# A change to a kernel

A Trainium2 kernel in Tile. Each change is traced through the code before it is run; then its result is given, and at the end why.

## The inputs

From the reference program:

~~~python
D_MODEL = 1024
BATCH = 1
SEQ = 256
DEPTH = 2
CHUNK = 64
CONV_CH = 512
CONV_K = 31
RET_HEADS = 4
RET_DK = 64
RET_DV = 128
RET_QK_W = RET_HEADS * RET_DK
RET_V_W = RET_HEADS * RET_DV
MIX_W = CONV_CH + RET_V_W
IN_W = 2 * CONV_CH + 2 * RET_QK_W + 2 * RET_V_W
ROPE_BASE = 10000.0
D_FF = 3584
N_EXPERTS = 8
TOP_K = 2
MOE_BLOCK = 256
N_DENSE = (DEPTH + 1) // 2
N_MOE = DEPTH // 2
ALPHA = (2.0 * DEPTH) ** 0.25
BETA = (8.0 * DEPTH) ** -0.25
LN_EPS = 1e-5
kernel_name = 'hybrid_conv_retention_moe_block'
_drawn_inputs = setup_inputs
def setup_inputs(seed: int = 0) -> dict:
    key = jax.random.key(seed)
    ks = jax.random.split(key, 20)
    def nrm(k, shape, scale):
        return jax.random.normal(k, shape, jnp.float32) * scale
    return {
        'x': nrm(ks[0], (BATCH, SEQ, D_MODEL), 1.0),
        'w_in': nrm(ks[1], (DEPTH, D_MODEL, IN_W), D_MODEL ** -0.5),
        'w_out': nrm(ks[2], (DEPTH, MIX_W, D_MODEL), BETA * MIX_W ** -0.5),
        'conv_w': nrm(ks[3], (DEPTH, CONV_K, CONV_CH), CONV_K ** -0.5),
        'conv_b': nrm(ks[4], (DEPTH, CONV_CH), 0.02),
        'conv_ln_g': 1.0 + nrm(ks[5], (DEPTH, CONV_CH), 0.02),
        'conv_ln_b': nrm(ks[6], (DEPTH, CONV_CH), 0.02),
        'ret_gn_g': 1.0 + nrm(ks[7], (DEPTH, RET_V_W), 0.02),
        'ln1_g': 1.0 + nrm(ks[8], (DEPTH, D_MODEL), 0.02),
        'ln1_b': nrm(ks[9], (DEPTH, D_MODEL), 0.02),
        'ln2_g': 1.0 + nrm(ks[10], (DEPTH, D_MODEL), 0.02),
        'ln2_b': nrm(ks[11], (DEPTH, D_MODEL), 0.02),
        'dense_w1': nrm(ks[12], (N_DENSE, D_MODEL, D_FF), D_MODEL ** -0.5),
        'dense_w3': nrm(ks[13], (N_DENSE, D_MODEL, D_FF), D_MODEL ** -0.5),
        'dense_w2': nrm(ks[14], (N_DENSE, D_FF, D_MODEL), BETA * D_FF ** -0.5),
        'moe_router': nrm(ks[15], (N_MOE, D_MODEL, N_EXPERTS), D_MODEL ** -0.5),
        'moe_w1': nrm(ks[16], (N_MOE, N_EXPERTS, D_MODEL, D_FF), D_MODEL ** -0.5),
        'moe_w3': nrm(ks[17], (N_MOE, N_EXPERTS, D_MODEL, D_FF), D_MODEL ** -0.5),
        'moe_w2': nrm(ks[18], (N_MOE, N_EXPERTS, D_FF, D_MODEL), BETA * D_FF ** -0.5),
    }
def setup_inputs(seed=0):
    import zlib
    import numpy as np
    out = dict(_drawn_inputs(seed))
    spreads = {}
    factors = {'conv_b': 3.884, 'conv_ln_g': 4.613, 'conv_ln_b': 5.503, 'ret_gn_g': 6.316}
    for name, (base, spread) in spreads.items():
        noise = np.random.default_rng([zlib.crc32(name.encode()), seed]).standard_normal(out[name].shape)
        drawn = base * np.exp(spread * noise) if base else spread * noise
        out[name] = __import__('jax').numpy.asarray(drawn.astype(out[name].dtype))
    for name, factor in factors.items():
        out[name] = (out[name] * factor).astype(out[name].dtype)
    return out
~~~

## The kernel

This version passes the check below. Lines that stand in the diff are not repeated here, as marked.

~~~python
import math
from contextlib import ExitStack
import numpy as np
import concourse.bass as bass
import concourse.tile as tile
from concourse import mybir
from concourse.bass import ds
from concourse._compat import with_exitstack
F32 = mybir.dt.float32
F32R = mybir.dt.float32r
BF = mybir.dt.bfloat16
I32 = mybir.dt.int32
AF = mybir.ActivationFunctionType
ALU = mybir.AluOpType
AX = mybir.AxisListType
D, S, DEPTH = 1024, 256, 2
CH, CK = 512, 31
H, DK, DV = 4, 64, 128
DFF, NE = 3584, 8
ALPHA = (2.0 * DEPTH) ** 0.25
EPS = 1e-5
KD = D // 128
NT = S // 128
PAD = CK - 1
NB = DFF // 512
MIXU = 14
# ... lines 27 to 82 stand in the diff
        ve = sm.tile(shape, F32, tag="ve", name="ve")
        v.tensor_scalar(ve, var, EPS, None, op0=ALU.add)
# ... lines 85 to 163 stand in the diff
                v.tensor_tensor(t2[:, :, s, :], pv[:, :, 1 - s, :],
                                rott[:, t, 1, 32 * s:32 * s + 32].unsqueeze(1).to_broadcast([128, 8, 32]), op=ALU.mult)
            o = qk[:, t, :].rearrange("p (g d) -> p g d", g=8)
# ... lines 167 to 196 stand in the diff
                    c0 = 256 if j else 128 * t
                    pe.matmul(p[:, h, :], PT[:, h, c0:c0 + 128], vt[:, j, 128 * h:128 * h + 128],
                              start=(j == 0), stop=(j == t), skip_group_check=True)
            st = sm.tile([128, H, 6], F32, tag="gst", name="gst")
            mv = sm.tile([128, H, 2], F32, tag="gmv", name="gmv")
            for h in range(H):
# ... lines 203 to 310 stand in the diff
    gp.iota(ie, pattern=[[0, NT], [1, NE]], base=-NE, channel_multiplier=0, allow_small_or_imprecise_dtypes=True)
    row = cst.tile([128, 128], F32, name="row")
    gp.iota(row, pattern=[[0, 128]], base=0, channel_multiplier=1, allow_small_or_imprecise_dtypes=True)
    tri = cst.tile([128, 128], BF, name="tri")
# ... lines 315 to 330 stand in the diff
        return a.unsqueeze(2).to_broadcast([128, NT, NE])
    def best(src, n):
        m = mo.tile([128, NT], F32, name=f"m{n}")
        v.tensor_reduce(m, src, axis=AX.X, op=ALU.max)
        q = mo.tile([128, NT, NE], F32, name=f"q{n}")
        v.tensor_tensor(q, src, bc(m), op=ALU.is_equal)
        v.tensor_tensor(q, q, ie, op=ALU.mult)
        i = mo.tile([128, NT], F32, name=f"i{n}")
        v.tensor_reduce(i, q, axis=AX.X, op=ALU.min)
        s = mo.tile([128, NT, NE], F32, name=f"s{n}")
        v.tensor_tensor(s, ie, bc(i), op=ALU.is_equal)
        return m, s
    m1, s1 = best(L, 1)
    L2 = mo.tile([128, NT, NE], F32, name="L2")
    v.scalar_tensor_tensor(L2, s1, -3.0e38, L, op0=ALU.mult, op1=ALU.add)
    m2, s2 = best(L2, 2)
    sel = mo.tile([128, NT, NE], F32, name="sel")
# ... lines 348 to 363 stand in the diff
    pe.matmul(pr[:, 1, :], ones, selb[:, 0, :], start=False, stop=True, skip_group_check=True)
    pe.matmul(pr[:, 2, :], ones, selb[:, 0, :], start=False, stop=False, skip_group_check=True)
    pe.matmul(pr[:, 2, :], ones, selb[:, 1, :], start=False, stop=True, skip_group_check=True)
    rk = mo.tile([128, NT, NE], F32, name="rk")
    v.scalar_tensor_tensor(rk, pr[:, 0:2, :], 1.0, sel, op0=ALU.add, op1=ALU.mult)
    v.tensor_scalar(rk, rk, -1.0, None, op0=ALU.add)
    cnt = mo.tile([128, 1], F32, name="cnt")
# ... lines 371 to 446 stand in the diff
        nonlocal ys
        if b == 0:
            ys = new_y()
        down(hT, [wm[e, 6 * b + 4], wm[e, 6 * b + 5]], ys, b == 0, b == NB - 1)
        if b == NB - 1:
            combine(ys, got[e][1], lambda t: gate[:, t, e:e + 1])
    for e in range(NE):
        for b in range(NB):
            if e % 2 == 1 and b == 3 and e + 1 < NE:
                fetch(e + 1)
            a = up([wm[e, 6 * b], wm[e, 6 * b + 1]], got[e][0])
            if todo:
                hT = turn(todo[2])
            cc = up([wm[e, 6 * b + 2], wm[e, 6 * b + 3]], got[e][0])
# ... lines 461 to 466 stand in the diff
        with tc.If(most > WIN):
            rk2 = mo.tile([128, NT, NE], F32, name="rk2")
            v.tensor_scalar(rk2, rk, -float(WIN), None, op0=ALU.add)
            with tc.For_i(0, NE, 1) as e:
                rc = mo.tile([128, NT, 2], F32, name="rc")
# ... lines 472 to 490 stand in the diff
    half = DK // 2
    inv = (10000.0 ** (-np.arange(half) / half)).astype(f)
    ang = (i.astype(f)[:, None] * inv[None, :]).astype(np.float64)
    cos, sin = np.cos(ang), np.sin(ang)
    rot = np.stack([np.concatenate([cos, cos], 1), np.concatenate([-sin, sin], 1)], 1)
    rot = rot.reshape(NT, 128, 2, DK).transpose(1, 0, 2, 3)
    mask = np.zeros((128, H, 384))
    for h in range(H):
        lg = math.log1p(-(2.0 ** (-5.0 - h)))
        m = np.exp(lg * np.abs(i[:, None] - i[None, :])) * (i[:, None] // 64 <= i[None, :] // 64) * DK ** -0.5
        mask[:, h, :256] = m[:128, :]
        mask[:, h, 256:] = m[128:, 128:]
    return rot.astype(f), mask.astype(f), np.eye(128, dtype=f)
def _rows(w, n):
    K, F = w.shape
    return w.reshape(K // 128 // n, n, 128, F).transpose(0, 2, 1, 3)
def _layout(inp):
    c = np.ascontiguousarray
    x = inp["x"].reshape(S, D)
    units = []
    for l in range(DEPTH):
        wi, wo = inp["w_in"][l], inp["w_out"][l]
        glu = wi[:, :2 * CH].reshape(KD, 128, 2, 4, 128).transpose(3, 1, 0, 2, 4)
        units += [glu.reshape(4, 128, 2048)]
        for g in range(3):
            units += [_rows(wi[:, 1024 + 512 * g:1536 + 512 * g], 4).reshape(2, 128, 2048)]
        units += [_rows(wo, 2).reshape(4, 128, 2048)]
    w1, w3, w2 = inp["dense_w1"][0], inp["dense_w3"][0], inp["dense_w2"][0]
    nf = DFF // 128
    a = np.stack([w1.reshape(KD, 128, nf, 128), w3.reshape(KD, 128, nf, 128)], 3)
    a = a.transpose(2, 1, 0, 3, 4).reshape(nf // 2, 2, 128, 2048)
    b = _rows(w2, 2).reshape(nf // 2, 1, 128, 2048)
    units += [np.concatenate([a, b], 1).reshape(nf // 2 * 3, 128, 2048)]
    ws = np.concatenate(units, 0)
    m1, m3, m2 = inp["moe_w1"][0], inp["moe_w3"][0], inp["moe_w2"][0]
    def cols(m):
        return m.reshape(NE, 2, 4, 128, NB, 512).transpose(0, 4, 1, 3, 2, 5).reshape(NE, NB, 2, 128, 2048)
    d = m2.reshape(NE, NB, 2, 2, 128, D).transpose(0, 1, 2, 4, 3, 5).reshape(NE, NB, 2, 128, 2048)
    wm = np.concatenate([cols(m1), cols(m3), d], 2).reshape(NE, FFU, 128, 2048)
    col = []
    for l in range(DEPTH):
        p = [inp["conv_w"][l].reshape(CK, 4, 128).transpose(2, 1, 0).reshape(128, 4 * CK)]
        for n in ("conv_b", "conv_ln_g", "conv_ln_b", "ret_gn_g"):
            p.append(inp[n][l].reshape(4, 128).T)
        col.append(np.concatenate(p, 1))
    col = np.stack(col, 1)
    lnp = np.stack([np.stack([inp[f"ln{i}_g"][l], inp[f"ln{i}_b"][l]]) for l in range(DEPTH) for i in (1, 2)])
    rot, mask, eye = _consts()
    return {
        "xT": c(x.T.reshape(KD, 128, S).transpose(1, 0, 2)),
        "x": c(x.reshape(NT, 128, D).transpose(1, 0, 2)),
        "ws": c(ws), "wm": c(wm), "cols": c(col), "lnp": c(lnp),
        "router": c(inp["moe_router"][0].reshape(KD, 128, NE).transpose(1, 0, 2)),
        "ident": eye, "rot": c(rot), "mask": c(mask),
    }
def kernel(**inputs):
    import concourse.bacc as _bacc
    import concourse.tile as _tile
    from concourse.bass_utils import run_bass_kernel_spmd as _run
    nc = _bacc.Bacc("TRN2", target_bir_lowering=False, num_devices=1)
    arrays, args = {}, []
    for name, a in _layout({k: np.asarray(a) for k, a in inputs.items()}).items():
        arrays[f"in_{name}_dram"] = a
        args.append(nc.dram_tensor(f"in_{name}_dram", a.shape, mybir.dt.from_np(a.dtype), kind="ExternalInput").ap())
    args.append(nc.dram_tensor("out_0_dram", (S, D), F32, kind="ExternalOutput").ap())
    with _tile.TileContext(nc) as tc:
        tile_hybrid(tc, *args)
    r = _run(nc, [arrays], core_ids=[0])
    return r.results[0]["out_0_dram"].reshape(1, S, D)
~~~

## The check

Each version is built for the chip and then run in the instruction-level simulator with its race detector on. The run must end, and the outputs must be finite and agree with the reference within bounds. A version can fail by a data race, a semaphore race, a deadlock, NaN or inf, wrong values, a read of memory that it has not written, or a refusal by the build. The simulator fills memory that was never written with NaN and refuses most reads of bytes that still belong to an earlier tile. Tile gives a tile its slot at its first write; tiles of one tag take their slots in the order in which the code first writes them, while other ready work may be reordered; a deadlock over slots is found when the kernel is built.

## Change 1, to the kernel above

~~~diff
--- before.py
+++ after.py
@@ -27,56 +27,73 @@
 FFU = 42
 WIN = 128
 GENERAL = True
+RAW1, RAW2, RAW3 = 6, 2, 2
+CONV_OFF = -400
+QK_NATIVE = True
+V_NATIVE = False
+POOL_GLU = 2
+LATE = 4
 C_CW, C_CB, C_CG, C_CBB, C_GN = 0, 124, 128, 132, 136
 NPC = 140
 @with_exitstack
 def tile_hybrid(ctx: ExitStack, tc, xT_in, x_in, ws, wm, cols, lnp, router, ident_in, rot, mask_in, out):
     nc = tc.nc
     v, sc, pe, gp = nc.vector, nc.scalar, nc.tensor, nc.gpsimd
+    A = slice(None)
     cst = ctx.enter_context(tc.tile_pool(name="cst", bufs=1))
+    raw = ctx.enter_context(tc.tile_pool(name="raw", bufs=RAW1))
+    spl = ctx.enter_context(tc.tile_pool(name="spl", bufs=4))
+    sm = ctx.enter_context(tc.tile_pool(name="sm", bufs=2))
     main = ctx.enter_context(tc.tile_pool(name="main", bufs=1))
-    raw = ctx.enter_context(tc.tile_pool(name="raw", bufs=5))
-    spl = ctx.enter_context(tc.tile_pool(name="spl", bufs=3))
-    sm = ctx.enter_context(tc.tile_pool(name="sm", bufs=2))
+    p1 = tc.alloc_tile_pool(name="p1", bufs=1, side="right")
+    pools = [raw] * RAW1
+    count = [0]
     def f32(ap):
         return ap.bitcast(F32)
-    def split(shape, src, pool, tag, bufs=None):
+    def tok(t):
+        return slice(128 * t, 128 * t + 128)
+    def half(h):
+        return slice(512 * h, 512 * h + 512)
+    def split(shape, src, pool, tag, bufs=None, eng=None):
         hi = pool.tile(shape, F32R, tag=tag + "h", name=tag + "h", bufs=bufs)
         lo = pool.tile(shape, F32R, tag=tag + "l", name=tag + "l", bufs=bufs)
         sc.copy(hi, src)
-        v.tensor_tensor(lo, src, f32(hi), op=ALU.subtract)
+        (eng or v).tensor_tensor(lo, src, f32(hi), op=ALU.subtract)
         return hi, lo
-    def unit(src):
-        r = raw.tile([128, 2048], F32, tag="raw", name="raw")
-        nc.sync.dma_start(r, src)
-        return split([128, 2048], r, spl, "w")
+    def load(src, parts=1):
+        pool = pools[count[0] % len(pools)]
+        count[0] += 1
+        r = pool.tile([128, 2048], F32, tag="raw", name="raw")
+        n = 2048 // parts
+        for i in range(parts):
+            nc.sync.dma_start(r[:, n * i:n * i + n], src[:, n * i:n * i + n])
+        return r
+    def halves(src, parts=1, eng=None):
+        r = load(src, parts)
+        return [split([128, 1024], r[:, 1024 * i:1024 * i + 1024], spl, "w", eng=eng) for i in range(2)]
     def mm3(o, a, b, first, last):
         pe.matmul(o, a[0], b[0], start=first, stop=False, skip_group_check=True)
         pe.matmul(o, a[0], b[1], start=False, stop=False, skip_group_check=True)
         pe.matmul(o, a[1], b[0], start=False, stop=last, skip_group_check=True)
     def two(p, *idx):
         return (p[0][idx], p[1][idx])
-    p1 = tc.alloc_tile_pool(name="p1", bufs=1, side="right")
-    xh = p1.tile([128, KD, S], F32R, tag="xh", name="xh")
-    xl = p1.tile([128, KD, S], F32R, tag="xl", name="xl")
-    for q in range(2):
-        r = raw.tile([128, 2048], F32, tag="raw", name="raw")
-        rv = r[:, :1024].rearrange("p (k t) -> p k t", k=4)
-        nc.sync.dma_start(rv, xT_in[:, 4 * q:4 * q + 4, :])
-        sc.copy(xh[:, 4 * q:4 * q + 4, :], rv)
-        v.tensor_tensor(xl[:, 4 * q:4 * q + 4, :], rv, f32(xh[:, 4 * q:4 * q + 4, :]), op=ALU.subtract)
-    colt = cst.tile([128, DEPTH, NPC], F32, name="colt")
-    nc.scalar.dma_start(colt, cols)
+    def view(p, pattern, **kw):
+        return [w.rearrange(pattern, **kw) for w in p]
+    xh = p1.tile([128, KD, S], F32R, name="xh")
+    xl = p1.tile([128, KD, S], F32R, name="xl")
+    xf = p1.tile([128, KD, S], F32, name="xf")
+    x = main.tile([128, NT, D], F32, name="x")
+    X = (xh, xl)
+    for q in range(4):
+        k = slice(2 * q, 2 * q + 2)
+        nc.sync.dma_start(xf[:, k, :], xT_in[:, k, :])
+        sc.copy(xh[:, k, :], xf[:, k, :])
+        v.tensor_tensor(xl[:, k, :], xf[:, k, :], f32(xh[:, k, :]), op=ALU.subtract)
+    colt = p1.tile([128, DEPTH, NPC], F32, name="colt")
     ident = cst.tile([128, 128], F32, name="ident")
-    nc.scalar.dma_start(ident, ident_in)
-    rott = cst.tile([128, NT, 2, DK], F32, name="rott")
-    nc.scalar.dma_start(rott, rot)
-    mask = cst.tile([128, H, 384], F32, name="mask")
-    nc.scalar.dma_start(mask, mask_in)
-    x = p1.tile([128, NT, D], F32, tag="x", name="x")
-    nc.scalar.dma_start(x, x_in)
+    rott = p1.tile([128, NT, 2, DK], F32, name="rott")
+    mask = p1.tile([128, H, 384], F32, name="mask")
     rt = cst.tile([128, KD, NE], F32, name="rt")
-    nc.scalar.dma_start(rt, router)
     neghalf = cst.tile([128, 8], F32, name="neghalf")
     v.memset(neghalf, -0.5)
     def rsqrt(shape, var):
@@ -85,79 +102,97 @@
         rs = sm.tile(shape, F32, tag="rs", name="rs")
         gp.tensor_tensor(rs, ve, neghalf[:, :shape[1]], op=ALU.pow)
         return rs
-    def ln_tile(t, parts, x_old, x_new, gt):
-        s = main.tile([128, D], F32, tag="s", name="s", bufs=2)
+    def norm(o, src, st, shape):
+        mv = sm.tile([128, 2], F32, tag="mv", name="mv")
+        v.bn_aggr(mv, st)
+        rs = rsqrt([128, 1], mv[:, 1:2])
+        nm = sm.tile([128, 1], F32, tag="nm", name="nm")
+        v.scalar_tensor_tensor(nm, mv[:, 0:1], -1.0, rs, op0=ALU.mult, op1=ALU.mult)
+        sc.activation(o, src, AF.Identity, scale=rs[:, 0:1], bias=nm[:, 0:1])
+    def ln_tile(t, parts, x, gt):
+        s = x[:, t, :] if parts is None else p1.tile([128, D], F32, tag="s", name="s", bufs=2)
         st = sm.tile([128, 2, 6], F32, tag="st", name="st")
         for h in range(2):
-            sl = slice(512 * h, 512 * h + 512)
             if parts is None:
-                src = x_old[:, t, sl]
+                src = x[:, t, half(h)]
             else:
-                v.scalar_tensor_tensor(s[:, sl], x_old[:, t, sl], ALPHA, parts[h], op0=ALU.mult, op1=ALU.add)
-                src = s[:, sl]
+                v.scalar_tensor_tensor(s[:, half(h)], x[:, t, half(h)], ALPHA, parts[h], op0=ALU.mult, op1=ALU.add)
+                src = s[:, half(h)]
             v.bn_stats(st[:, h, :], src)
         mv = sm.tile([128, 2], F32, tag="mv", name="mv")
         v.bn_aggr(mv, st)
         rs = rsqrt([128, 1], mv[:, 1:2])
         for h in range(2):
-            sl = slice(512 * h, 512 * h + 512)
-            src = x_old[:, t, sl] if parts is None else s[:, sl]
-            v.scalar_tensor_tensor(s[:, sl], src, mv[:, 0:1], gt[:, 0, sl], op0=ALU.subtract, op1=ALU.mult)
-            v.scalar_tensor_tensor(x_new[:, t, sl], s[:, sl], rs[:, 0:1], gt[:, 1, sl], op0=ALU.mult, op1=ALU.add)
+            src = s[:, half(h)]
+            v.scalar_tensor_tensor(s[:, half(h)], src, mv[:, 0:1], gt[:, 0, half(h)], op0=ALU.subtract, op1=ALU.mult)
+            v.scalar_tensor_tensor(x[:, t, half(h)], s[:, half(h)], rs[:, 0:1], gt[:, 1, half(h)],
+                                   op0=ALU.mult, op1=ALU.add)
     def load_lnp(i):
         gt = main.tile([128, 2, D], F32, tag="gt", name="gt")
-        nc.scalar.dma_start(gt, bass.AP(tensor=lnp.tensor, offset=lnp.offset + i * 2 * D, ap=[[0, 128], [D, 2], [1, D]]))
+        nc.sync.dma_start(gt, bass.AP(tensor=lnp.tensor, offset=lnp.offset + i * 2 * D, ap=[[0, 128], [D, 2], [1, D]]))
         return gt
-    def to_xT(psum, x_new, want_t=True):
-        xh = p1.tile([128, KD, S], F32R, tag="xh", name="xh")
-        xl = p1.tile([128, KD, S], F32R, tag="xl", name="xl")
-        for k in range(0, KD, 2):
-            p = psum.tile([128, 2, S], F32, tag="wk", name="wk")
-            for t in range(NT):
-                for j in range(2):
-                    pe.transpose(p[:, j, 128 * t:128 * t + 128], x_new[:, t, 128 * (k + j):128 * (k + j) + 128], ident)
-            sc.copy(xh[:, k:k + 2, :], p)
-            v.tensor_tensor(xl[:, k:k + 2, :], p, f32(xh[:, k:k + 2, :]), op=ALU.subtract)
-        return xh, xl
-    def mixer(l, X, x, psum, mp):
-        gt = load_lnp(2 * l)
+    def turn_x(t, psum, parts, full):
+        for k in range(0, KD, 4):
+            p = psum.tile([128, 4, 128], F32, tag="wk", name="wk")
+            for j in range(4):
+                pe.transpose(p[:, j, :], x[:, t, 128 * (k + j):128 * (k + j) + 128], ident)
+            if parts:
+                sc.copy(xh[:, k:k + 4, tok(t)], p)
+                v.tensor_tensor(xl[:, k:k + 4, tok(t)], p, f32(xh[:, k:k + 4, tok(t)]), op=ALU.subtract)
+            if full:
+                sc.copy(xf[:, k:k + 4, tok(t)], p)
+    def mixer(l, psum, mp):
         c = colt[:, l, :]
-        u = mp.tile([128, 4, PAD + S], F32, tag="u", name="u")
+        u = mp.tile([128, 4, PAD + S], F32, name="u")
         v.memset(u[:, :, :PAD], 0.0)
-        cv = mp.tile([128, 4, S], F32, tag="cv", name="cv")
-        mh = mp.tile([128, 8, S], F32R, tag="mh", name="mh")
-        ml = mp.tile([128, 8, S], F32R, tag="ml", name="ml")
+        cv = mp.tile([128, 4, S], F32, name="cv")
+        cvp = [psum.tile([128, 2, S], F32, tag="acc", name="acc") for _ in range(2)]
+        m = mp.tile([128, 8, S], F32, name="m")
         base = l * MIXU
+        qk = mp.tile([128, NT, 512], F32, name="qk")
+        qkT = mp.tile([128, 2, 2, S], F32, name="qkT")
+        vt = mp.tile([128, NT, 512], F32, name="vt")
+        sgt = mp.tile([128, NT, 512], F32, name="sgt")
+        PT = mp.tile([128, H, 384], F32, name="PT")
+        rz = mp.tile([128, NT, 512], F32, name="rz")
+        cn = mp.tile([128, NT, CH], F32, name="cn")
         def conv(cc):
             w = colt[:, l, C_CW + cc * CK:C_CW + cc * CK + CK]
-            o = cv[:, cc, :]
+            o = cvp[cc // 2][:, cc % 2, :]
             v.tensor_scalar(o, u[:, cc, 0:S], w[:, 0:1], c[:, C_CB + cc:C_CB + cc + 1], op0=ALU.mult, op1=ALU.add)
             for k in range(1, CK):
                 v.scalar_tensor_tensor(o, u[:, cc, k:k + S], w[:, k:k + 1], o, op0=ALU.mult, op1=ALU.add)
-        for cc in range(4):
-            W = unit(ws[base + cc])
-            W = [w.rearrange("p (k a f) -> p k a f", k=KD, a=2) for w in W]
+            sc.copy(cv[:, cc, :], o)
+        def glu(cc):
+            W = [view(w, "p (k a f) -> p k a f", k=4, a=2) for w in halves(ws[base + cc], 2 if l == 0 and cc == 0 else 1, gp if cc >= POOL_GLU else None)]
             p = psum.tile([128, 2, S], F32, tag="wk", name="wk")
-            for a in range(2):
-                for k in range(KD):
-                    mm3(p[:, a, :], two(W, slice(None), k, a), two(X, slice(None), k), k == 0, k == KD - 1)
+            for i in range(2):
+                for a in range(2):
+                    for k in range(4):
+                        mm3(p[:, a, :], two(W[i], A, k, a), two(X, A, 4 * i + k), i == 0 and a == 0 and k == 0,
+                            i == 1 and k == 3)
             sg = mp.tile([128, S], F32, tag="sgl", name="sgl", bufs=2)
             sc.activation(sg, p[:, 1, :], AF.Sigmoid)
             v.tensor_tensor(u[:, cc, PAD:], p[:, 0, :], sg, op=ALU.mult)
-            with tc.high_priority(offset=-400):
+            with tc.high_priority(offset=CONV_OFF):
                 conv(cc)
-        def proj(g):
-            ps = [psum.tile([128, 512], F32, tag="wk", name="wk") for _ in range(NT)]
-            for q in range(2):
-                W = unit(ws[base + 4 + 2 * g + q])
-                W = [w.rearrange("p (k f) -> p k f", k=4) for w in W]
-                for t in range(NT):
-                    for k in range(4):
-                        mm3(ps[t], two(X, slice(None), 4 * q + k, slice(128 * t, 128 * t + 128)),
-                            two(W, slice(None), k), q == 0 and k == 0, q == 1 and k == 3)
-            return ps
-        qk = mp.tile([128, NT, 512], F32, tag="qk", name="qk")
-        for t, p in enumerate(proj(0)):
+        class Proj:
+            def __init__(self, g, native):
+                self.native = native
+                if native:
+                    W = [load(ws[base + 4 + 2 * g + q]) for q in range(2)]
+                    self.W = [w.rearrange("p (k f) -> p k f", k=4) for w in W]
+                else:
+                    self.W = [view(w, "p (k f) -> p k f", k=2) for q in range(2) for w in halves(ws[base + 4 + 2 * g + q], 1, gp)]
+            def run(self, t):
+                p = psum.tile([128, 512], F32, tag="wk", name="wk")
+                for k in range(KD):
+                    if self.native:
+                        pe.matmul(p, xf[:, k, tok(t)], self.W[k // 4][:, k % 4, :], start=k == 0, stop=k == KD - 1)
+                    else:
+                        mm3(p, two(X, A, k, tok(t)), two(self.W[k // 2], A, k % 2), k == 0, k == KD - 1)
+                return p
+        def rotary(t, p):
             pv = p.rearrange("p (g s d) -> p g s d", g=8, s=2)
             t2 = mp.tile([128, 8, 2, 32], F32, tag="t2", name="t2")
             for s in range(2):
@@ -167,30 +202,20 @@
             v.tensor_tensor(o, p.rearrange("p (g d) -> p g d", g=8),
                             rott[:, t, 0, :].unsqueeze(1).to_broadcast([128, 8, 64]), op=ALU.mult)
             v.tensor_tensor(qk[:, t, :], qk[:, t, :], t2.rearrange("p g s d -> p (g s d)"), op=ALU.add)
-        qkT = mp.tile([128, 2, 2, S], F32, tag="qkT", name="qkT")
-        for i in range(2):
-            p = psum.tile([128, 2, S], F32, tag="wk", name="wk")
-            for t in range(NT):
+        def turn_qk(t):
+            p = psum.tile([128, 2, 2, 128], F32, tag="wk", name="wk")
+            for i in range(2):
                 for hp in range(2):
-                    pe.transpose(p[:, hp, 128 * t:128 * t + 128],
-                                 qk[:, t, 256 * i + 128 * hp:256 * i + 128 * hp + 128], ident)
-            sc.copy(qkT[:, i], p)
-        vt = mp.tile([128, NT, 512], F32, tag="vt", name="vt")
-        for t, p in enumerate(proj(1)):
-            sc.copy(vt[:, t, :], p)
-        PT = mp.tile([128, H, 384], F32, tag="PT", name="PT")
-        for h in range(H):
+                    pe.transpose(p[:, i, hp, :], qk[:, t, 256 * i + 128 * hp:256 * i + 128 * hp + 128], ident)
+            sc.copy(qkT[:, :, :, tok(t)], p)
+        def scores(h):
             r0, hp = 64 * (h % 2), h // 2
             p = psum.tile([128, 512], F32, tag="wk", name="wk")
             pe.matmul(p[:, 0:256], qkT[r0:r0 + 64, 1, hp, 0:128], qkT[r0:r0 + 64, 0, hp, :], start=True, stop=True)
             pe.matmul(p[:, 256:384], qkT[r0:r0 + 64, 1, hp, 128:256], qkT[r0:r0 + 64, 0, hp, 128:256],
                       start=True, stop=True)
             v.tensor_tensor(PT[:, h, :], p[:, :384], mask[:, h, :], op=ALU.mult)
-        sgt = mp.tile([128, NT, 512], F32, tag="sgt", name="sgt")
-        for t, p in enumerate(proj(2)):
-            sc.activation(sgt[:, t, :], p, AF.Silu)
-        rz = mp.tile([128, NT, 512], F32, tag="rz", name="rz")
-        for t in range(NT):
+        def retain(t):
             p = psum.tile([128, H, DV], F32, tag="wk", name="wk")
             for h in range(H):
                 for j in range(t + 1):
@@ -203,108 +228,146 @@
                 v.bn_stats(st[:, h, :], p[:, h, :])
                 v.bn_aggr(mv[:, h, :], st[:, h, :])
             rs = rsqrt([128, H], mv[:, :, 1])
+            nm = sm.tile([128, H], F32, tag="gnm", name="gnm")
+            v.scalar_tensor_tensor(nm, mv[:, :, 0], -1.0, rs, op0=ALU.mult, op1=ALU.mult)
             for h in range(H):
-                v.tensor_scalar(rz[:, t, 128 * h:128 * h + 128], p[:, h, :], mv[:, h, 0:1], rs[:, h:h + 1],
-                                op0=ALU.subtract, op1=ALU.mult)
+                sc.activation(rz[:, t, 128 * h:128 * h + 128], p[:, h, :], AF.Identity, scale=rs[:, h:h + 1],
+                              bias=nm[:, h:h + 1])
             v.tensor_tensor(rz[:, t, :], rz[:, t, :], sgt[:, t, :], op=ALU.mult)
-        for k in range(0, 4, 2):
+        def turn_r(k):
             p = psum.tile([128, 2, S], F32, tag="wk", name="wk")
-            for t in range(NT):
-                for j in range(2):
-                    pe.transpose(p[:, j, 128 * t:128 * t + 128], rz[:, t, 128 * (k + j):128 * (k + j) + 128], ident)
             for j in range(2):
-                gcol = c[:, C_GN + k + j:C_GN + k + j + 1]
-                sc.activation(mh[:, 4 + k + j, :], p[:, j, :], AF.Copy, scale=gcol)
-                v.scalar_tensor_tensor(ml[:, 4 + k + j, :], p[:, j, :], gcol, f32(mh[:, 4 + k + j, :]),
-                                       op0=ALU.mult, op1=ALU.subtract)
-        M = (mh, ml)
-        acc = [[psum.tile([128, 512], F32, tag="acc", name="acc") for _ in range(2)] for _ in range(NT)]
-        def wout(q, first, last):
-            W = unit(ws[base + 10 + q])
-            W = [w.rearrange("p (m f) -> p m f", m=2) for w in W]
-            for t in range(NT):
-                for m in range(2):
-                    for h in range(2):
-                        mm3(acc[t][h], two(M, slice(None), 2 * q + m, slice(128 * t, 128 * t + 128)),
-                            two(W, slice(None), m, slice(512 * h, 512 * h + 512)), first and m == 0, last and m == 1)
-        wout(2, True, False)
-        wout(3, False, False)
-        cn = mp.tile([128, NT, CH], F32, tag="cn", name="cn")
-        for t in range(NT):
+                for t in range(NT):
+                    pe.transpose(p[:, j, tok(t)], rz[:, t, 128 * (k + j):128 * (k + j) + 128], ident)
+            for j in range(2):
+                sc.activation(m[:, 4 + k + j, :], p[:, j, :], AF.Copy, scale=c[:, C_GN + k + j:C_GN + k + j + 1])
+        acc = [[None, None], [None, None]]
+        Wo = [None] * 4
+        def wout(t, h, qs, first):
+            if acc[t][h] is None:
+                acc[t][h] = psum.tile([128, 512], F32, tag="acc", name="acc")
+            for q in qs:
+                if Wo[q] is None:
+                    Wo[q] = load(ws[base + 10 + q]).rearrange("p (m f) -> p m f", m=2)
+                for i in range(2):
+                    pe.matmul(acc[t][h], m[:, 2 * q + i, tok(t)], Wo[q][:, i, half(h)],
+                              start=first and q == qs[0] and i == 0, stop=not first and q == qs[-1] and i == 1,
+                              skip_group_check=True)
+        def conv_ln(t):
             p = psum.tile([128, CH], F32, tag="wk", name="wk")
             for k in range(4):
-                pe.transpose(p[:, 128 * k:128 * k + 128], cv[:, k, 128 * t:128 * t + 128], ident)
+                pe.transpose(p[:, 128 * k:128 * k + 128], cv[:, k, tok(t)], ident)
             st = sm.tile([128, 6], F32, tag="cst", name="cstt")
             v.bn_stats(st, p)
-            mv = sm.tile([128, 2], F32, tag="cmv", name="cmv")
-            v.bn_aggr(mv, st)
-            rs = rsqrt([128, 1], mv[:, 1:2])
-            v.tensor_scalar(cn[:, t, :], p, mv[:, 0:1], rs[:, 0:1], op0=ALU.subtract, op1=ALU.mult)
-        for k in range(0, 4, 2):
-            p = psum.tile([128, 2, S], F32, tag="wk", name="wk")
-            for t in range(NT):
-                for j in range(2):
-                    pe.transpose(p[:, j, 128 * t:128 * t + 128], cn[:, t, 128 * (k + j):128 * (k + j) + 128], ident)
-            sl = mp.tile([128, 2, S], F32, tag="sl", name="sl", bufs=2)
-            for j in range(2):
-                sc.activation(sl[:, j, :], p[:, j, :], AF.Silu, bias=c[:, C_CBB + k + j:C_CBB + k + j + 1],
-                              scale=c[:, C_CG + k + j:C_CG + k + j + 1])
-            sc.copy(mh[:, k:k + 2, :], sl)
-            v.tensor_tensor(ml[:, k:k + 2, :], sl, f32(mh[:, k:k + 2, :]), op=ALU.subtract)
-        wout(0, False, False)
-        wout(1, False, True)
-        x2 = p1.tile([128, NT, D], F32, tag="x", name="x")
-        for t in range(NT):
-            ln_tile(t, acc[t], x, x2, gt)
-        return x2
-    def dense(X, x, psum, dp):
+            norm(cn[:, t, :], p, st, None)
+        def turn_c(t):
+            p = psum.tile([128, 4, 128], F32, tag="wk", name="wk")
+            for k in range(4):
+                pe.transpose(p[:, k, :], cn[:, t, 128 * k:128 * k + 128], ident)
+            for k in range(4):
+                sc.activation(m[:, k, tok(t)], p[:, k, :], AF.Silu, bias=c[:, C_CBB + k:C_CBB + k + 1],
+                              scale=c[:, C_CG + k:C_CG + k + 1])
+        if l > 0:
+            QK = Proj(0, True)
+            rotary(0, QK.run(0))
+        for cc in range(4):
+            glu(cc)
+            if l == 0 and cc == 0:
+                nc.sync.dma_start(colt, cols)
+                nc.sync.dma_start(rott, rot)
+                nc.sync.dma_start(ident, ident_in)
+        if l == 0:
+            nc.sync.dma_start(mask, mask_in)
+            QK = Proj(0, QK_NATIVE)
+            rotary(0, QK.run(0))
+        rotary(1, QK.run(1))
+        V = Proj(1, V_NATIVE)
+        for t in range(NT):
+            p = V.run(t)
+            sc.copy(vt[:, t, :], p)
+            turn_qk(t)
+        for h in range(H):
+            scores(h)
+        G = Proj(2, False)
+        for t in range(NT):
+            p = G.run(t)
+            sc.activation(sgt[:, t, :], p, AF.Silu)
+        if l == 0:
+            nc.sync.dma_start(x, x_in)
+            nc.sync.dma_start(rt, router)
+        gt = load_lnp(2 * l)
+        for t in range(NT):
+            retain(t)
+        for k in (0, 2):
+            turn_r(k)
+        for h in range(2):
+            wout(0, h, (2, 3), True)
+        for t in range(NT):
+            conv_ln(t)
+        for h in range(2):
+            wout(1, h, (2, 3), True)
+        for t in range(NT):
+            turn_c(t)
+        for t in range(NT):
+            for h in range(2):
+                wout(t, h, (0, 1), False)
+            ln_tile(t, acc[t], x, gt)
+            if l == 0:
+                turn_x(t, psum, True, False)
+    def dense(psum, dp):
         gt = load_lnp(1)
         base = DEPTH * MIXU
+        nf = DFF // 128
         acc = [[psum.tile([128, 512], F32, tag="acc", name="acc") for _ in range(2)] for _ in range(NT)]
-        nf = DFF // 128
-        W2 = {}
-        def down(f, hp):
-            if f % 2 == 0:
-                W = unit(ws[base + f // 2 * 3 + 2])
-                W2[0] = [w.rearrange("p (m f) -> p m f", m=2) for w in W]
-            for t in range(NT):
-                for h in range(2):
-                    mm3(acc[t][h], two(hp, slice(None), slice(128 * t, 128 * t + 128)),
-                        two(W2[0], slice(None), f % 2, slice(512 * h, 512 * h + 512)), f == 0, f == nf - 1)
-        prev = None
+        W2, hs = {}, {}
+        def down(f, t, hs_=(0, 1)):
+            if f not in W2:
+                W = halves(ws[base + f // 2 * 3 + 2])
+                W2[f], W2[f + 1] = W
+            for h in hs_:
+                mm3(acc[t][h], two(hs[f], A, tok(t)), two(W2[f], A, half(h)), f == 0, f == nf - 1)
         for f in range(nf):
-            W = unit(ws[base + f // 2 * 3 + f % 2])
-            W = [w.rearrange("p (k a f) -> p k a f", k=KD, a=2) for w in W]
+            W = [view(w, "p (k a f) -> p k a f", k=4, a=2) for w in halves(ws[base + f // 2 * 3 + f % 2])]
             p = psum.tile([128, 2, S], F32, tag="wk", name="wk")
-            for a in range(2):
-                for k in range(KD):
-                    mm3(p[:, a, :], two(W, slice(None), k, a), two(X, slice(None), k), k == 0, k == KD - 1)
-            if prev is not None:
-                down(f - 1, prev)
+            for i in range(2):
+                for a in range(2):
+                    for k in range(4):
+                        mm3(p[:, a, :], two(W[i], A, k, a), two(X, A, 4 * i + k), i == 0 and a == 0 and k == 0,
+                            i == 1 and k == 3)
+            if 0 < f < nf - LATE + 1:
+                for t in range(NT):
+                    down(f - 1, t)
             sg = dp.tile([128, S], F32, tag="sg", name="sg", bufs=2)
             sc.activation(sg, p[:, 0, :], AF.Silu)
             hh = dp.tile([128, S], F32, tag="hh", name="hh", bufs=2)
             v.tensor_tensor(hh, p[:, 1, :], sg, op=ALU.mult)
-            prev = split([128, S], hh, dp, "hs", 2)
-        down(nf - 1, prev)
-        x2 = p1.tile([128, NT, D], F32, tag="x", name="x")
-        for t in range(NT):
-            ln_tile(t, acc[t], x, x2, gt)
-        return x2
+            hs[f] = split([128, S], hh, dp, "hs", LATE + 1)
+        for t in range(NT):
+            if t < NT - 1:
+                for f in range(nf - LATE, nf):
+                    down(f, t)
+            else:
+                for h in range(2):
+                    for f in range(nf - LATE, nf):
+                        down(f, t, (h,))
+            ln_tile(t, acc[t], x, gt)
+            turn_x(t, psum, True, True)
     with tc.tile_pool(name="ps1", bufs=4, space=bass.MemoryType.PSUM) as psum:
-        with tc.tile_pool(name="mp0", bufs=1, side="right") as mp:
-            x = mixer(0, (xh, xl), x, psum, mp)
-            X = to_xT(psum, x)
-        with tc.tile_pool(name="dp", bufs=1, side="right") as dp:
-            x = dense(X, x, psum, dp)
-            X = to_xT(psum, x)
-        with tc.tile_pool(name="mp1", bufs=1, side="right") as mp:
-            x = mixer(1, X, x, psum, mp)
-            X = to_xT(psum, x)
-    mo = ctx.enter_context(tc.tile_pool(name="mo", bufs=1))
-    pac = ctx.enter_context(tc.tile_pool(name="pac", bufs=4, space=bass.MemoryType.PSUM))
-    py = ctx.enter_context(tc.tile_pool(name="py", bufs=2, space=bass.MemoryType.PSUM))
-    ptp = ctx.enter_context(tc.tile_pool(name="ptp", bufs=2, space=bass.MemoryType.PSUM))
+        with tc.tile_pool(name="mp0", bufs=1, side="right", reuse_waits="tile") as mp:
+            mixer(0, psum, mp)
+        with tc.tile_pool(name="dp", bufs=1, side="right", reuse_waits="tile") as dp:
+            dense(psum, dp)
+        with tc.tile_pool(name="mp1", bufs=1, side="right", reuse_waits="tile") as mp:
+            mixer(1, psum, mp)
+        for t in range(NT):
+            turn_x(t, psum, False, True)
+    mo = ctx.enter_context(tc.tile_pool(name="mo", bufs=1, reuse_waits="tile"))
+    raw2 = ctx.enter_context(tc.tile_pool(name="raw2", bufs=RAW2, reuse_waits="tile"))
+    pools[:] = [raw] * RAW1 + [raw2] * RAW2
+    count[0] %= RAW1
+    pac = ctx.enter_context(tc.tile_pool(name="pac", bufs=4, space=bass.MemoryType.PSUM, reuse_waits="tile"))
+    py = ctx.enter_context(tc.tile_pool(name="py", bufs=2, space=bass.MemoryType.PSUM, reuse_waits="tile"))
+    ptp = ctx.enter_context(tc.tile_pool(name="ptp", bufs=2, space=bass.MemoryType.PSUM, reuse_waits="tile"))
     iota = cst.tile([128, 128], F32, name="iota")
     gp.iota(iota, pattern=[[1, 128]], base=0, channel_multiplier=0, allow_small_or_imprecise_dtypes=True)
     ie = cst.tile([128, NT, NE], F32, name="ie")
@@ -315,16 +378,10 @@
     v.tensor_tensor(tri, row, iota, op=ALU.is_lt)
     ones = cst.tile([128, 128], BF, name="ones")
     v.memset(ones, 1.0)
-    gt = load_lnp(3)
-    xn = split([128, NT, D], x, mo, "xn")
-    acc = mo.tile([128, NT, D], F32, name="accx")
-    v.tensor_scalar(acc, x, ALPHA, None, op0=ALU.mult)
-    rts = split([128, KD, NE], rt, mo, "rts")
     pl = ptp.tile([128, NT, NE], F32, tag="tp", name="pl")
     for t in range(NT):
         for k in range(KD):
-            mm3(pl[:, t, :], two(X, slice(None), k, slice(128 * t, 128 * t + 128)), two(rts, slice(None), k),
-                t == 0 and k == 0, t == NT - 1 and k == KD - 1)
+            pe.matmul(pl[:, t, :], xf[:, k, tok(t)], rt[:, k, :], start=k == 0, stop=k == KD - 1, skip_group_check=True)
     L = mo.tile([128, NT, NE], F32, name="L")
     v.tensor_copy(L, pl)
     def bc(a):
@@ -348,16 +405,6 @@
     v.tensor_tensor(sel, s1, s2, op=ALU.add)
     selb = mo.tile([128, NT, NE], BF, name="selb")
     v.tensor_copy(selb, sel)
-    g = mo.tile([128, 4, NT], F32, name="g")
-    v.tensor_tensor(g[:, 0], m2, m1, op=ALU.subtract)
-    sc.activation(g[:, 1], g[:, 0], AF.Exp)
-    v.tensor_scalar(g[:, 0], g[:, 1], 1.0, None, op0=ALU.add)
-    v.reciprocal(g[:, 2], g[:, 0])
-    v.tensor_tensor(g[:, 3], g[:, 1], g[:, 2], op=ALU.mult)
-    gate = mo.tile([128, NT, NE], F32, name="gate")
-    v.tensor_tensor(gate, s1, bc(g[:, 2]), op=ALU.mult)
-    v.tensor_tensor(s2, s2, bc(g[:, 3]), op=ALU.mult)
-    v.tensor_tensor(gate, gate, s2, op=ALU.add)
     pr = ptp.tile([128, NT + 1, NE], F32, tag="tp", name="pr")
     pe.matmul(pr[:, 0, :], tri, selb[:, 0, :], start=True, stop=True, skip_group_check=True)
     pe.matmul(pr[:, 1, :], tri, selb[:, 1, :], start=False, stop=False, skip_group_check=True)
@@ -371,76 +418,93 @@
     v.tensor_reduce(cnt, pr[:, 2, :], axis=AX.X, op=ALU.max)
     cnti = mo.tile([128, 1], I32, name="cnti")
     v.tensor_copy(cnti, cnt)
-    p1.release()
-    mo = ctx.enter_context(tc.tile_pool(name="mo2", bufs=1))
+    xn = [mo.tile([128, NT, D], F32R, name="xnh"), mo.tile([128, NT, D], F32R, name="xnl")]
+    for t in range(NT):
+        sc.copy(xn[0][:, t, :], x[:, t, :])
+        v.tensor_tensor(xn[1][:, t, :], x[:, t, :], f32(xn[0][:, t, :]), op=ALU.subtract)
     def gather(rk_of, n):
-        P = mo.tile([128, NT, n * 128], F32R, tag="P", name="P", bufs=2)
-        for i in range(n):
-            for t in range(NT):
+        P = mo.tile([128, NT, n * 128], F32R, tag="P", name="P")
+        for t in range(NT):
+            for i in range(n):
                 v.tensor_scalar(P[:, t, 128 * i:128 * i + 128], iota, rk_of(i, t), None, op0=ALU.is_equal)
-        gh = mo.tile([128, KD, n * 128], F32R, tag="gh", name="gh", bufs=2)
-        gl = mo.tile([128, KD, n * 128], F32R, tag="gl", name="gl", bufs=2)
+        gs = [[mo.tile([128, KD, 128], F32R, tag=tag, name=tag, bufs=3) for tag in ("gh", "gl")] for i in range(n)]
         for k in range(0, KD, 2):
-            p = ptp.tile([128, 2, n * 128], F32, tag="tp", name="pg")
+            p = ptp.tile([128, 2, n, 128], F32, tag="tp", name="pg")
             for j in range(2):
                 for t in range(NT):
                     for i in range(2):
-                        pe.matmul(p[:, j, :], xn[i][:, t, 128 * (k + j):128 * (k + j) + 128], P[:, t, :],
+                        pe.matmul(p[:, j, :, :], xn[i][:, t, 128 * (k + j):128 * (k + j) + 128], P[:, t, :],
                                   start=(j == 0 and t == 0 and i == 0), stop=(t == NT - 1 and i == 1),
                                   skip_group_check=True)
-            sc.copy(gh[:, k:k + 2, :], p)
-            v.tensor_tensor(gl[:, k:k + 2, :], p, f32(gh[:, k:k + 2, :]), op=ALU.subtract)
+            for i in range(n):
+                sc.copy(gs[i][0][:, k:k + 2, :], p[:, :, i, :])
+                v.tensor_tensor(gs[i][1][:, k:k + 2, :], p[:, :, i, :], f32(gs[i][0][:, k:k + 2, :]), op=ALU.subtract)
         PT = mo.tile([128, n, S], F32R, tag="PTx", name="PTx", bufs=2)
         p = ptp.tile([128, n, S], F32, tag="tp", name="pt")
         for i in range(n):
             for t in range(NT):
-                pe.transpose(p[:, i, 128 * t:128 * t + 128], f32(P[:, t, 128 * i:128 * i + 128]), ident)
+                pe.transpose(p[:, i, tok(t)], f32(P[:, t, 128 * i:128 * i + 128]), ident)
         sc.copy(PT, p)
-        return (gh, gl), PT
+        return gs, PT
     def combine(y, PT, gate_of):
-        ys = [split([128, 512], y[h], mo, f"y{h}", 1) for h in range(2)]
         for h in range(2):
+            ys = split([128, 512], y[h], mo2, "ys", 2)
             for t in range(NT):
                 p = ptp.tile([128, 512], F32, tag="tp", name="pc")
                 for i in range(2):
-                    pe.matmul(p, PT[:, 128 * t:128 * t + 128], ys[h][i], start=(i == 0), stop=(i == 1))
-                o = acc[:, t, 512 * h:512 * h + 512]
+                    pe.matmul(p, PT[:, tok(t)], ys[i], start=(i == 0), stop=(i == 1))
+                o = acc[:, t, half(h)]
                 v.scalar_tensor_tensor(o, p, gate_of(t), o, op0=ALU.mult, op1=ALU.add)
     def up(srcs, G):
         p = pac.tile([128, 512], F32, tag="ac", name="ac")
         for q in range(2):
-            W = unit(srcs[q])
-            W = [w.rearrange("p (k f) -> p k f", k=4) for w in W]
+            W = [view(w, "p (k f) -> p k f", k=2) for w in halves(srcs[q])]
             for k in range(4):
-                mm3(p, two(G, slice(None), 4 * q + k), two(W, slice(None), k), q == 0 and k == 0, q == 1 and k == 3)
+                mm3(p, two(G, A, 4 * q + k), two(W[k // 2], A, k % 2), q == 0 and k == 0, q == 1 and k == 3)
         return p
     def act(a, cc):
-        sg = mo.tile([128, 512], F32, tag="sg", name="sg", bufs=1)
+        sg = mo2.tile([128, 512], F32, tag="sg", name="sg", bufs=1)
         sc.activation(sg, a, AF.Silu)
-        hh = mo.tile([128, 512], F32, tag="hh", name="hh", bufs=2)
+        hh = mo2.tile([128, 512], F32, tag="hh", name="hh", bufs=2)
         v.tensor_tensor(hh, cc, sg, op=ALU.mult)
         return hh
     def turn(hh):
         p = ptp.tile([128, 4, 128], F32, tag="tp", name="ph")
         for j in range(4):
             pe.transpose(p[:, j, :], hh[:, 128 * j:128 * j + 128], ident)
-        return split([128, 4, 128], p, mo, "ht", 2)
+        return split([128, 4, 128], p, mo2, "ht", 2)
     def down(hT, srcs, y, first, last):
         for q in range(2):
-            W = unit(srcs[q])
-            W = [w.rearrange("p (m f) -> p m f", m=2) for w in W]
+            W = halves(srcs[q])
             for m in range(2):
                 for h in range(2):
-                    mm3(y[h], two(hT, slice(None), 2 * q + m), two(W, slice(None), m, slice(512 * h, 512 * h + 512)),
+                    mm3(y[h], two(hT, A, 2 * q + m), two(W[m], A, half(h)),
                         first and q == 0 and m == 0, last and q == 1 and m == 1)
     def new_y():
         return [py.tile([128, 512], F32, tag="y", name="y") for _ in range(2)]
     got = {}
     def fetch(e0):
-        G, PT = gather(lambda i, t: rk[:, t, e0 + i:e0 + i + 1], 2)
+        gs, PT = gather(lambda i, t: rk[:, t, e0 + i:e0 + i + 1], 2)
         for i in range(2):
-            got[e0 + i] = ([a[:, :, 128 * i:128 * i + 128] for a in G], PT[:, i, :])
+            got[e0 + i] = (gs[i], PT[:, i, :])
     fetch(0)
+    g = mo.tile([128, 4, NT], F32, name="g")
+    v.tensor_tensor(g[:, 0], m2, m1, op=ALU.subtract)
+    sc.activation(g[:, 1], g[:, 0], AF.Exp)
+    v.tensor_scalar(g[:, 0], g[:, 1], 1.0, None, op0=ALU.add)
+    v.reciprocal(g[:, 2], g[:, 0])
+    v.tensor_tensor(g[:, 3], g[:, 1], g[:, 2], op=ALU.mult)
+    gate = mo.tile([128, NT, NE], F32, name="gate")
+    v.tensor_tensor(gate, s1, bc(g[:, 2]), op=ALU.mult)
+    v.tensor_tensor(s2, s2, bc(g[:, 3]), op=ALU.mult)
+    v.tensor_tensor(gate, gate, s2, op=ALU.add)
+    acc = x
+    v.tensor_scalar(acc, x, ALPHA, None, op0=ALU.mult)
+    p1.release()
+    raw3 = ctx.enter_context(tc.tile_pool(name="raw3", bufs=RAW3, reuse_waits="tile"))
+    mo2 = ctx.enter_context(tc.tile_pool(name="mo2", bufs=1, reuse_waits="tile"))
+    pools[:] = [raw] * RAW1 + [raw2] * RAW2 + [raw3] * RAW3
+    count[0] %= RAW1 + RAW2
     todo = None
     ys = None
     def finish(e, b, hT):
@@ -461,6 +525,7 @@
             if todo:
                 finish(todo[0], todo[1], hT)
             todo = (e, b, act(a, cc))
+    gt = load_lnp(3)
     finish(todo[0], todo[1], turn(todo[2]))
     if GENERAL:
         most = nc.values_load(cnti[0:1, 0:1], min_val=0, max_val=S)
@@ -472,19 +537,19 @@
                 for t in range(NT):
                     v.tensor_copy(rc[:, t, 0:1], rk2[:, t, ds(e, 1)])
                     v.tensor_copy(rc[:, t, 1:2], gate[:, t, ds(e, 1)])
-                G, PT = gather(lambda i, t: rc[:, t, 0:1], 1)
+                gs, PT = gather(lambda i, t: rc[:, t, 0:1], 1)
                 yy = new_y()
                 for b in range(NB):
                     def src(i):
                         return wm[ds(e, 1), 6 * b + i].rearrange("o p f -> (o p) f")
-                    a = up([src(0), src(1)], G)
-                    cc = up([src(2), src(3)], G)
+                    a = up([src(0), src(1)], gs[0])
+                    cc = up([src(2), src(3)], gs[0])
                     hT = turn(act(a, cc))
                     down(hT, [src(4), src(5)], yy, b == 0, b == NB - 1)
                 combine(yy, PT[:, 0, :], lambda t: rc[:, t, 1:2])
     for t in range(NT):
-        ln_tile(t, None, acc, acc, gt)
-        nc.sync.dma_start(out[128 * t:128 * t + 128, :], acc[:, t, :])
+        ln_tile(t, None, acc, gt)
+        nc.sync.dma_start(out[tok(t), :], acc[:, t, :])
 def _consts():
     f = np.float32
     i = np.arange(S)
~~~

### Trace

1. The hunks in order.
   - Constants and pools: `raw` bufs 5 to 6, `spl` 3 to 4 with half-size tiles, and `p1` on the right.
   - Set-up: `xf` added; `x` moves from `p1` to `main`; `colt`, `rott`, `mask` move to `p1`; the five `nc.scalar.dma_start` loads and the router load go.
   - `norm`, `ln_tile` in place, `turn_x` in place.
   - Mixer: `cvp` puts the convolution in two PSUM tiles of tag `acc`; `glu`, `rotary`, `scores`, `retain` become functions, `proj` becomes the class `Proj` and `wout` takes other arguments, all called in a new order with the loads between them.
   - Dense: the last `LATE` units run token by token.
   - MoE: raw fp32 router matmul, `gs` with 3 slots, `acc = x`, pools `raw2`, `raw3`, `mo2`.

2. Pool space while `p1` still lives, in bytes per partition.
   - `raw` 6*8192 = 49152; `spl` 4*2*4096 = 32768; `main` x 8192 and gt 8192 = 16384.
   - `p1`: xh, xl, xf 24576, colt 2*140*4 = 1120, rott 1024, mask 6144, s 8192 = 41056.
   - `cst` is about 2400 and `sm` about 1000.
   - `mo`: xn 16384, P 2048, gs 2*3*4096 = 24576, PTx 4096 = 47104, plus about 1200 of small tiles.
   - `raw2` 16384.
   - The sum is about 207450, against about 208 KiB. Some 5500 bytes remain, so this fits. After the release `raw3` 16384 and `mo2` (ys 8192, sg 2048, hh 4096, ht 8192 = 22528) take 38912, inside the freed 41056.

3. The mixer peak: `u` 4576, cv 4096, m 8192, qk, qkT, vt, sgt, rz, cn 24576, PT 6144, t2 2048, sgl 2048 make 51680. With 49152 + 32768 + 16384 + 41056 and 3400 it is about 194440. Space closes here too.

4. PSUM banks: `ps1` has tags `wk` and `acc` at 4 bufs, 8 banks. Each `cvp` tile is 2*256*4 = 2048 bytes, one bank. The two `cvp` tiles plus `acc[0][0]` and `acc[0][1]` fill tag `acc`. `wout(1, h, (2, 3), True)` needs the `cvp` slots, whose last reads are `sc.copy(cv[:, cc, :], o)`. Those copies depend only on the GLU and the taps, not on `wout(1)`, so no cycle over slots appears.

5. Are the convolution's operands legal? `v.scalar_tensor_tensor(o, u[:, cc, k:k + S], w[:, k:k + 1], o, ...)` has one PSUM tensor input, one SBUF input and an fp32 PSUM output. The Trainium skill's PSUM page allows the Vector engine one PSUM tensor input and 4-byte writes, so this form is legal. The bank shared by channels 0 and 1 is ordered by tile tracking.

6. Accumulation in `glu`: `start` is true only at i = 0, a = 0, k = 0. That clears the written-bits of the whole bank, so a = 1's first matmul finds them clear and overwrites. At i = 1 both halves add. The last is i = 1, k = 3. `pl` starts again at t = 1, but t = 0's group has ended by then and clearing bits leaves its data. Both sound.

7. The moved loads need a writer before each first read. The old set-up wrote `nc.scalar.dma_start(colt, cols)` right after the tile call. The new set-up has only `colt = p1.tile([128, DEPTH, NPC], F32, name="colt")`. The one remaining writer is in the mixer:
   `glu(cc)` / `if l == 0 and cc == 0:` / `nc.sync.dma_start(colt, cols)`.
   Does anything inside `glu(0)` read `colt`?

8. First trip, l = 0, cc = 0. `glu(0)` loads unit 0 in two parts, runs 48 matmuls, writes `u[:, 0, PAD:]`, then enters `with tc.high_priority(offset=CONV_OFF):` and calls `conv(cc)` directly. `conv` takes `w = colt[:, l, C_CW + cc * CK:...]`, columns 0 to 30, and its first instruction is
   `v.tensor_scalar(o, u[:, cc, 0:S], w[:, 0:1], c[:, C_CB + cc:C_CB + cc + 1], ...)`,
   with bias column 124. Thirty more taps read columns 1 to 30. All 31 instructions are created before control returns to the loop and the DMA into `colt` is created.

9. Could the offset of -400 place the DMA ahead of the taps? Priority chooses among ready instructions, while dependencies come from the order in which accesses are traced. At the trace of the first tap, `colt` has no earlier write, so no read-after-write edge exists. The later DMA gets a write-after-read edge on the taps, which keeps it behind them. Lower priority therefore delays the taps and the DMA together; it cannot swap them. Moreover the slot comes at the first write, and that write lies after this read. No other line writes `colt`.

10. Channels 1 to 3 of layer 0 and all of layer 1 read `colt` after the DMA, so only channel 0 of layer 0 is hit. That is still 31 reads of bytes no instruction has written.

11. The other deferred loads. `rott` and `ident` are issued after `glu(0)`; their first reads are `rotary(0, ...)` after the loop and `turn_qk`, later in the code. `mask` is loaded before `Proj(0, QK_NATIVE)` and read in `scores`. `x` and `rt` are issued before the first `ln_tile` and the router matmul. Only `colt` has its reader in front of its writer.

12. Remaining MoE places. `gs` has 3 slots: `fetch(0)` takes two, and `fetch(2)` at e = 1, b = 3 takes the third and expert 0's, whose `up` calls have ended. `PTx` keeps 2 slots, and expert 0's `combine` runs at e = 1, b = 0. `acc = x` is scaled after `xn` is split from `x`, so tracking orders those reads before the write. `ln_tile` with `parts` None uses `x` itself, so the released `p1` is not touched.

13. The `gp` subtraction for channels 2 and 3 and for the split projections reads and writes SBUF only (`lo`, `r`, `hi`), so GpSimd never meets PSUM. The native matmuls pair fp32 with fp32.

14. Weighing: the one fault found is the read of `colt` by `conv(0)` of layer 0 before its only load, certain on every schedule and early in the kernel. NaN in the convolution output would be its consequence, but the unwritten read itself is met first. The forecast is that the run or the build stops on a read of memory never written.

Verdict before the run: it reads memory that it has not written, or goes out of bounds (chance of passing: 4 in 100).

### Result

The version read memory that it had not written, or went out of bounds.

~~~text
RuntimeError: Attempt to read data for sbuf tensor colt_89 (id: 10) accessed memory that's uninitialized
~~~

## Trying a fix

Steps 7 to 10 of the trace found this fault: `colt_89` in the message is the SBUF tile `colt`, read by the taps of `conv(0)` inside `glu(0)` of layer 0, before its only load. The repair puts that load in front of the first `glu(cc)` call.

~~~diff
--- before.py
+++ after.py
@@ -272,7 +272,8 @@
             rotary(0, QK.run(0))
         for cc in range(4):
+            if l == 0 and cc == 0:
+                nc.sync.dma_start(colt, cols)
             glu(cc)
             if l == 0 and cc == 0:
-                nc.sync.dma_start(colt, cols)
                 nc.sync.dma_start(rott, rot)
                 nc.sync.dma_start(ident, ident_in)
~~~

Every tap now follows the load of `colt` in the traced order, so each read waits for that write. No tile or byte is added. `rott` and `ident` are still loaded before their first reads. The remaining risk is a later fault that this early stop hid, such as one in the reused pools, in the three `gs` slots or in the values; the traced counts speak against it. Chance of passing: 84 in 100.

The patched version passed the check.

The pass shows that, with `colt` loaded before `glu(0)`, no read of unwritten memory stops the check on the paths that it ran, and that no hidden second fault stops the check; the patched version was not run on a chip. The patch cures the fault. It gives up only one placement of the change: the `colt` load no longer stands behind unit 0's loads in the code. The other moved loads need no mending.

## Why change 1 failed

The rule that decides the case is that a tile's first read must be traced after a write to it, since Tile takes dependencies from the order in which the code makes the accesses. It comes from the code and Tile's dependency tracking. Before the change, set-up protected these lines: `nc.scalar.dma_start(colt, cols)` stood right after the tile call, ahead of the mixer.

A chip would be harmed too: by the code's order, channel 0 of layer 0 would be convolved with whatever bytes lay there (not run).

The trace in hindsight. The forecast was right, and by the real cause; steps 7 to 9 decided it and hold. The recounts hold as well: 31 instructions per channel, 48 matmuls in `glu` (2*2*4*3), about 207450 bytes in step 2, and 38912 needed against 41056 freed. The 2400 bytes for `cst` can be counted from the printed tiles; step 2's "about 1000" for `sm` and its figure for the small `mo` tiles are estimates. The patched version differs from the failing one only in where the `colt` load stands, so its pass settles, for the checker, the doubts on space, the `cvp` slots in tag `acc`, the convolution in PSUM and the three `gs` slots.

To carry over. When set-up loads are moved later in the code, find the first read of each loaded tile, through every nested function called before the new load, and check that the load is traced first; a priority offset does not reorder a read past a later write.
